# A change to a kernel

A Trainium2 kernel in Tile for eight cores. Each change is traced through the code before it is run; then its result is given, and at the end why.

## The inputs

From the reference program:

~~~python
D_MODEL = 1024
BATCH = 1
SEQ = 1024
DEPTH = 4
N_MIXERS = 3
BLOCK_Q = 128
EPS = 1e-6
GLA_HEADS = 4
GLA_KEY_DIM = D_MODEL // 2
GLA_VAL_DIM = D_MODEL
GLA_DK = GLA_KEY_DIM // GLA_HEADS
GLA_DV = GLA_VAL_DIM // GLA_HEADS
GLA_GATE_RANK = 16
GLA_GATE_NORMALIZER = 16.0
GLA_CHUNK = 64
GLA_IN = 2 * GLA_KEY_DIM + 2 * GLA_VAL_DIM + GLA_GATE_RANK
MLA_HEADS = 16
MLA_Q_RANK = 256
MLA_KV_RANK = 128
MLA_NOPE = 128
MLA_ROPE = 64
MLA_V = 128
MLA_WIDTH = MLA_HEADS * MLA_V
MLA_IN = MLA_Q_RANK + MLA_KV_RANK + MLA_ROPE + MLA_WIDTH
ROPE_THETA = 10000.0
SB_HEADS = 16
SB_HEAD_DIM = 64
SB_WIDTH = SB_HEADS * SB_HEAD_DIM
SB_IN = 4 * SB_WIDTH
N_GLA_LAYERS = (DEPTH + 2) // 3
N_MLA_LAYERS = (DEPTH + 1) // 3
N_SB_LAYERS = DEPTH // 3
kernel_name = "interleaved_gla_mla_stickbreaking_trunk"
_drawn_inputs = setup_float32
def setup_float32(seed: int = 0) -> dict:
    key = jax.random.key(0)
    ks = jax.random.split(key, 20)
    def w(k, shape, fan_in):
        return jax.random.normal(k, shape, jnp.float32) * (fan_in ** -0.5)
    def gain(k, shape):
        return 1.0 + 0.01 * jax.random.normal(k, shape, jnp.float32)
    nA, nB, nC = N_GLA_LAYERS, N_MLA_LAYERS, N_SB_LAYERS
    return {
        "x": jax.random.normal(ks[0], (BATCH, SEQ, D_MODEL), jnp.float32),
        "norm_g": gain(ks[1], (DEPTH, D_MODEL)),
        "final_g": gain(ks[2], (D_MODEL,)),
        "gla_w_in": w(ks[3], (nA, D_MODEL, GLA_IN), D_MODEL),
        "gla_w_gate2": w(ks[4], (nA, GLA_GATE_RANK, GLA_KEY_DIM), GLA_GATE_RANK),
        "gla_b_gate": 0.1 * jax.random.normal(ks[5], (nA, GLA_KEY_DIM), jnp.float32),
        "gla_norm_g": gain(ks[6], (nA, GLA_DV)),
        "gla_w_out": w(ks[7], (nA, GLA_VAL_DIM, D_MODEL), GLA_VAL_DIM),
        "mla_w_in": w(ks[8], (nB, D_MODEL, MLA_IN), D_MODEL),
        "mla_q_norm_g": gain(ks[9], (nB, MLA_Q_RANK)),
        "mla_kv_norm_g": gain(ks[10], (nB, MLA_KV_RANK)),
        "mla_w_uq": w(ks[11], (nB, MLA_Q_RANK, MLA_HEADS * (MLA_NOPE + MLA_ROPE)), MLA_Q_RANK),
        "mla_w_ukv": w(ks[12], (nB, MLA_KV_RANK, MLA_HEADS * (MLA_NOPE + MLA_V)), MLA_KV_RANK),
        "mla_w_out": w(ks[13], (nB, MLA_WIDTH, D_MODEL), MLA_WIDTH),
        "sb_w_in": w(ks[14], (nC, D_MODEL, SB_IN), D_MODEL),
        "sb_w_out": w(ks[15], (nC, SB_WIDTH, D_MODEL), SB_WIDTH),
    }
def setup_float32(seed=0):
    import zlib
    import numpy as np
    out = dict(_drawn_inputs(seed))
    spreads = {}
    factors = {'norm_g': 2.99,
     'final_g': 5.568,
     'gla_norm_g': 6.571,
     'mla_q_norm_g': 8.0,
     'mla_kv_norm_g': 8.0}
    for name, (base, spread) in spreads.items():
        noise = np.random.default_rng([zlib.crc32(name.encode()), seed]).standard_normal(out[name].shape)
        drawn = base * np.exp(spread * noise) if base else spread * noise
        out[name] = __import__('jax').numpy.asarray(drawn.astype(out[name].dtype))
    for name, factor in factors.items():
        out[name] = (out[name] * factor).astype(out[name].dtype)
    return out
def setup_inputs():
    return {k: jnp.asarray(v).astype(jnp.bfloat16) for k, v in setup_float32(0).items()}
~~~

## The kernel

This version passes the check below. Parts that the changes do not touch are left out, as marked.

~~~python
import contextlib
import numpy as np
import ml_dtypes
import concourse.bass as bass
from concourse import mybir
from concourse.libnrt import PhysicalAddress, get_dma_mask_from_physical
from concourse.replica_groups import logical_to_physical_core_id
DT = mybir.dt.bfloat16
H = mybir.dt.float16
F32 = mybir.dt.float32
AF = mybir.ActivationFunctionType
ALU = mybir.AluOpType
AX = mybir.AxisListType
G8 = [list(range(8))]
MESH = ("core_a", "core_b", "hbm")
EPS = 1e-6
# ... lines 17 to 52 left out
class K:
    pass
# ... lines 55 to 64 left out
def _build(tc, nc, ins, out, wp, ap, kp):
# ... lines 66 to 70 left out
    pid = nc.sync.partition_id()
    cur = K()
    @contextlib.contextmanager
    def banks(n1, n2, ns=0):
        with tc.psum_pool(name="ps", bufs=1, reuse_waits="tile") as pp:
            cur.pp, cur.n1, cur.n2, cur.ns = pp, n1, n2, ns
            yield
    def b1(shape, dt=F32):
        return cur.pp.tile(shape, dt, name="b1", tag="b1", bufs=cur.n1)
# ... lines 80 to 94 left out
    ident, _, m1, cm, mla_neg, sb_neg, ntri, nones, mend = (cst[:, 128 * i:128 * i + 128] for i in range(9))
    m2 = cst[:, 1152:1160]
    ident16, hident, xident, oident = (cst16[:, 128 * i:128 * i + 128] for i in range(4))
# ... lines 98 to 112 left out
    gB = [None] * 5
    def load_gain(i):
        src = ins["norm_g"][i:i + 1, :] if i < 4 else ins["final_g"][:].unsqueeze(0)
        t = wp.tile([128, 1024], DT, name="gain", tag="gain", bufs=2)
        (nc.sync.dma_start if i == 0 else wload)(out=t[:], in_=src.to_broadcast([128, 1024]))
        gB[i] = t
    def s2(i, shape, dt=DT):
        return kp.tile(shape, dt, name=f"s2_{i}", tag=f"s2_{i}", bufs=1)
    g0row = wp.tile([128, 1024], DT, name="gain", tag="gain", bufs=2)[0:1, :]
# ... lines 122 to 133 left out
        w.part = [None] * 4
# ... lines 135 to 144 left out
    def load_gla_out(w, j, tag_out):
        w.out = wp.tile([128, 8, 1024], DT, name="gla_out", tag=tag_out)
# ... lines 147 to 149 left out
    def load_mla():
        w = K()
        win = ins["mla_w_in"][0].rearrange("(k p) n -> p k n", p=128)
        w.lat = wp.tile([128, 8, 512], DT, name="mla_lat", tag="mla_lat")
        for k in range(0, 8, 2):
            wload(out=w.lat[:, k:k + 2, 0:448], in_=win[:, k:k + 2, 0:448])
        w.uq = wp.tile([128, 2, 384], DT, name="mla_uq")
        wload(out=w.uq[:], in_=ins["mla_w_uq"][0].rearrange("(k p) n -> p k n", p=128))
        w.ukv = wp.tile([128, 512], DT, name="mla_ukv")
# ... lines 159 to 161 left out
        w.tok = wp.tile([128, 128], H, name="tabtok")
        nc.sync.dma_start(out=w.tok[:], in_=d_tok[bass.ds(pid * 128, 128), :])
        w.tab = wp.tile([128, 2048], H, name="tabt")
        wload(out=w.tab[:], in_=d_tabt[:, :])
        w.g = []
        for i in range(2):
            t = wp.tile([128, 8, 1024], DT, name=f"mla_g{i}", tag=f"slotC{i}")
# ... lines 169 to 172 left out
            w.g.append(t)
        w.out = []
        wo = ins["mla_w_out"][0].rearrange("(k p) n -> p k n", p=128)
        for i in range(8):
            t = wp.tile([128, 2, 1024], DT, name=f"mla_out{i}", tag=f"slotD{i}")
            for k in range(2):
                wload(out=t[:, k], in_=wo[:, 2 * i + k])
            w.out.append(t)
        return w
    def mla_swaps(w):
        nc.gpsimd.tensor_copy(w.lat[:, :, 448:480], w.lat[:, :, 416:448])
        nc.gpsimd.tensor_copy(w.lat[:, :, 480:512], w.lat[:, :, 384:416])
        w.qr = wp.tile([128, 2, 128], DT, name="mla_qr")
        w.qs = wp.tile([128, 2, 128], DT, name="mla_qs")
        for h in range(2):
            o = 192 * h + 128
            nc.gpsimd.tensor_copy(w.qr[:, :, 64 * h:64 * h + 64], w.uq[:, :, o:o + 64])
            nc.gpsimd.tensor_copy(w.qs[:, :, 64 * h:64 * h + 32], w.uq[:, :, o + 32:o + 64])
            nc.gpsimd.tensor_copy(w.qs[:, :, 64 * h + 32:64 * h + 64], w.uq[:, :, o:o + 32])
    sbw = ins["sb_w_in"][0].rearrange("(k p) n -> p k n", p=128)
    def load_sb_qkv(w):
        def cols(dst, lo, n):
            st = 1024 // n
            for k in range(0, 8, st):
                wload(out=dst[:, k:k + st], in_=sbw[:, k:k + st, lo:lo + n])
        w.k = wp.tile([128, 8, 1024], DT, name="sb_k", tag="gla_w2")
        cols(w.k, 1024, 1024)
        w.q = wp.tile([128, 8, 1024], DT, name="sb_q", tag="gla_w3")
        cols(w.q, 0, 1024)
        w.v = []
        for i in range(2):
            w.v.append(wp.tile([128, 8, 512], DT, name=f"sb_v{i}", tag=f"gla_w{i}"))
            cols(w.v[i], 2048 + 512 * i, 512)
    def load_sb_g(w):
        w.g = wp.tile([128, 8, 1024], DT, name="sb_g", tag="slotC0")
        for k in range(8):
            wload(out=w.g[:, k], in_=sbw[:, k, 3072:4096])
    def load_sb_out(w):
        w.out = wp.tile([128, 8, 1024], DT, name="sb_out", tag="slotB")
# ... lines 212 to 214 left out
    wg0 = K()
    load_gla(0, wg0)
    load_gla_out(wg0, 0, "slotB")
    cfg.depth = 3
    load_gain(1)
    wm = load_mla()
    ws = K()
# ... lines 222 to 230 stand in the diff
    def warm(n):
        p = b1([128, 512])
# ... lines 233 to 244 stand in the diff
            if gain is None:
                gain = self.gb[:, sl]
            if add is not None:
                nc.vector.tensor_tensor(out=x[:, sl], in0=x[:, sl], in1=add, op=ALU.add)
# ... lines 249 to 281 stand in the diff
            m = min(4, n - c)
            pt = b1([128, m, 128], H)
            for i in range(m):
                nc.tensor.transpose(pt[:, i], src[:, 128 * (c + i):128 * (c + i) + 128], ident16)
            if c % 8 == 0:
# ... lines 287 to 355 stand in the diff
        cq = s2(0, [128, 4, 128], F32)
        em = s2(1, [128, 4, 128], F32)
        ep = s2(2, [128, 4, 128], F32)
        pkv = [b1([128, 2, 256]) for _ in range(2)]
        for h in range(4):
            nc.tensor.matmul(pkv[h // 2][:, h % 2], kdec[:, 128 * h:128 * h + 128], v[:, 256 * h:256 * h + 256],
# ... lines 362 to 370 stand in the diff
        pkT, pqT = b1([128, 4, 128]), b1([128, 4, 128])
        for i, p in ((1, pkT), (0, pqT)):
            for h in range(4):
                for k in range(8):
                    nc.tensor.matmul(p[:, h], w.part[i][:, k, 128 * h:128 * h + 128], hT[:, k],
                                     start=k == 0, stop=k == 7)
        kf = s2(16, [128, 4, 128], F32)
        nc.vector.tensor_tensor(out=kf[:], in0=pkT[:], in1=em[:], op=ALU.mult)
        khi = s2(0, [128, 2, 4, 128])
        klo = s2(17, [128, 2, 4, 128])
        nc.scalar.copy(khi[:, 0], kf[:])
        kx = s2(12, [128, 2, 4, 64], H)
# ... lines 383 to 389 stand in the diff
            for e in range(2):
                sl = slice(64 * e, 64 * e + 64)
                nc.vector.scalar_tensor_tensor(out=snd2[:, r, sl], in0=snd2[:, r - 1, sl],
                                               scalar=rcv[:, r - 1, 64:65], in1=rcvb[:, r - 1, sl],
                                               op0=ALU.mult, op1=ALU.add)
            if r == 4:
                nc.vector.scalar_tensor_tensor(out=qf[:], in0=pqT[:], scalar=128.0 ** -0.5, in1=ep[:],
                                               op0=ALU.mult, op1=ALU.mult)
# ... lines 398 to 406 stand in the diff
                                in0=qf[:].rearrange("p h (e t) -> p h e t", e=2),
# ... lines 408 to 431 stand in the diff
                sl = slice(64 * e, 64 * e + 64)
                trip = [(khi, khi), (klo, khi), (khi, klo)]
                for i, (ka, qa) in enumerate(trip):
                    nc.tensor.matmul(pat[sl, h, sl], ka[:, 0, h, sl], qa[:, 1, h, sl], start=i == 0, stop=i == 2)
        for h in range(4):
            nc.tensor.matmul(pat[0:64, h, 64:128], kx[:, 0, h], kx[:, 1, h], start=True, stop=True)
        nc.scalar.copy(at[0:64, :, 64:128], pat[0:64, :, 64:128])
        for e in range(2):
# ... lines 440 to 446 stand in the diff
            nc.tensor.matmul(p, at[:, h], v[:, 256 * h:256 * h + 256], start=True, stop=False)
            nc.tensor.matmul(p, qt[:, h], sin[:, 2 * h:2 * h + 2].rearrange("p a b -> p (a b)"),
                             start=False, stop=True)
        gssq = kp.tile([128, 4], F32, name="gssq", tag="gssq")
        junk = kp.tile([128, 256], DT, name="gjunk", tag="gjunk", bufs=1)
# ... lines 452 to 486 stand in the diff
            for k in range(8):
                nc.tensor.matmul(pg[:, i], wgt[:, k, 128 * (c + i):128 * (c + i) + 128], hT[:, k],
                                 start=k == 0, stop=k == 7)
        th = s2(11 + (c // 4) % 2, [128, 4, 128], H)
        nc.scalar.activation(th[:], pg[:], AF.Tanh, scale=0.5)
        def end():
# ... lines 493 to 506 stand in the diff
        ssq = kp.tile([128, 2], F32, name="lssq", tag="lssq")
        sgT = [s2(15 + i, [128, 8, 128], H) for i in range(2)]
        pga = b1([128, 4, 128])
        def gate_a(m):
            for k in range(8):
                nc.tensor.matmul(pga[:, m], w.g[0][:, k, 128 * m:128 * m + 128], hT[:, k], start=k == 0, stop=k == 7)
        def lat_T(a):
            pt = b2([128, 2, 128], H)
            for i in range(2):
                o = 256 * a + 128 * i
                nc.tensor.transpose(pt[:, i], lat[:, o:o + 128], ident16)
            if a:
                nc.scalar.copy(lsnd[:, 2:4], pt[:])
            else:
# ... lines 521 to 534 stand in the diff
        lat_T(1)
        gate_a(1)
# ... lines 537 to 548 stand in the diff
        g_end = gate_T(hT, w.g[0], 4, sgT[0][:, 4:8])
        lt = latT[:].rearrange("p k r t -> p k (r t)")
        qn = [s2(h, [128, 1024], H) for h in range(2)]
        kn = [s2(2 + h, [128, 1024], H) for h in range(2)]
        qr = [s2(4, [128, 1024], H), s2(17, [128, 1024], H)]
# ... lines 554 to 557 left out
        def kproj(h):
# ... lines 559 to 562 left out
            nc.scalar.copy(kn[h][:], p[:])
        def vproj(c):
            p = b2([128, 4, 256])
            for i in range(4):
                nc.tensor.matmul(p[:, i].rearrange("p (h x) -> p h x", h=2),
                                 lt[:, 2, 512 * c + 128 * i:512 * c + 128 * i + 128], wv, start=True, stop=True)
            if c:
                nc.vector.tensor_copy(vv[c][:], p[:])
            else:
                nc.scalar.copy(vv[c][:], p[:])
        def qproj(h):
# ... lines 574 to 578 left out
            nc.scalar.mul(qn[h][:], p[:], 192.0 ** -0.5)
        def qrope(c):
# ... lines 581 to 583 left out
            for dst, wt, off in ((ta, w.qr, 0), (tb, w.qs, 1024)):
                p = b1([128, 512])
                for k in range(2):
                    nc.tensor.matmul(p[:], wt[:, k], lt[:, k, sl], start=k == 0, stop=k == 1)
                nc.vector.tensor_tensor(out=dst[:], in0=p[:], in1=w.tab[:, off + 512 * c:off + 512 * c + 512], op=ALU.mult)
            for h in range(2):
                hs = slice(64 * h, 64 * h + 64)
                nc.vector.tensor_tensor(out=qr[h][hs, sl], in0=ta[hs], in1=tb[hs], op=ALU.add)
        kproj(0)
        vproj(1)
        kproj(1)
        g_end()
        load_sb_g(ws)
        qrope(1)
        qproj(0)
        rec, osnds = [], []
        for h in range(2):
            osnds.append(s2(9 + 2 * h, [128, 8, 128], H))
            rec.append(s2(10 + 2 * h, [128, 8, 128], H))
        units = [(h, i) for h in range(2) for i in (7, 3, 6, 2, 5, 1, 4, 0)]
        NU = len(units)
        st = [K() for _ in units]
# ... lines 606 to 615 left out
        def rowmax(u):
            nk = 128 * (units[u][1] + 1)
            st[u].nb = kp.tile([128, 1], F32, name="nb", tag="nb", bufs=4)
            nc.vector.tensor_reduce(st[u].nb[:], st[u].ps[:, 0:nk], axis=AX.X, op=ALU.max, negate=True)
        def expu(u):
# ... lines 621 to 623 left out
            ls = st[u].ls = kp.tile([128, 1], F32, name="ls", tag="ls", bufs=4)
            nc.scalar.activation(st[u].pe[:, 0:nk], st[u].ps[:, 0:nk], AF.Exp, bias=st[u].nb[:], accum_out=ls[:])
        def diag(u):
            rc = kp.tile([128, 1], F32, name="rc", tag="rc", bufs=4)
            nc.vector.reciprocal(rc[:], st[u].ls[:])
            st[u].dg = kp.tile([128, 128], H, name="dg", tag="dg", bufs=4)
            nc.vector.tensor_scalar(st[u].dg[:], hident, rc[:], None, op0=ALU.mult)
        def ptrans(u):
            i = units[u][1]
            st[u].pt = []
            for c in range(0, i + 1, 4):
                m = min(4, i + 1 - c)
                p = b1([128, 4, 128])
                for jj in range(m):
                    nc.tensor.matmul(p[:, jj], st[u].pe[:, 128 * (c + jj):128 * (c + jj) + 128], st[u].dg[:],
                                     start=True, stop=True)
                st[u].pt.append((c, m, p))
            st[u].ptt = s2(7 + u % 2, [128, 8, 128], H)
            for c, m, p in st[u].pt:
                if c == 0:
                    nc.scalar.copy(st[u].ptt[:, c:c + m], p[:, 0:m])
                else:
                    nc.vector.tensor_copy(st[u].ptt[:, c:c + m], p[:, 0:m])
        def pv(u):
            h, i = units[u]
            pot = b1([128, 128])
# ... lines 650 to 652 left out
            if i >= 4:
                nc.scalar.copy(osnds[h][:, i], pot[:])
            else:
                nc.vector.tensor_copy(osnds[h][:, i], pot[:])
            if i == 0:
                with tc.collective(replica_groups=G8, shared_outs=[rec[h][:]], sems=1) as cc:
                    n = cc.remote_dma_broadcast_einops(rec[h][:], osnds[h][:], remote_sem=cc.sems[0],
                                                       rearrange="R p S t -> S p R t")
                    cc.wait_inc(cc.sems[0], n, acquire=[rec[h][:]])
        def gated(h):
            for i in range(2):
                nc.vector.tensor_tensor(out=rec[h][:, 4 * i:4 * i + 4], in0=rec[h][:, 4 * i:4 * i + 4],
                                        in1=sgT[i][:].rearrange("p (r h) t -> p r h t", h=2)[:, :, h], op=ALU.mult)
        def gate_1(m):
            pg = b1([128, 128])
            for k in range(8):
                nc.tensor.matmul(pg[:], w.g[1][:, k, 128 * m:128 * m + 128], hT[:, k], start=k == 0, stop=k == 7)
            th = kp.tile([128, 128], H, name="th1", tag="th1")
            def end():
                nc.scalar.activation(th[:], pg[:], AF.Tanh, scale=0.5)
                nc.vector.scalar_tensor_tensor(out=sgT[1][:, m], in0=th[:], scalar=1.0, in1=pg[:],
                                               op0=ALU.add, op1=ALU.mult)
# ... lines 675 to 678 left out
        vproj(0)
# ... lines 680 to 682 left out
        for u in range(NU + 2):
# ... lines 684 to 696 left out
            if 0 <= u - 2 < NU:
                pv(u - 2)
# ... lines 699 to 702 left out
                g_end()
        gated(0)
        return rec, gated
    def mla_out(w, rec, gated, gb):
        load_sb_out(ws)
# ... lines 708 to 735 stand in the diff
                nc.tensor.matmul(p[:], hT[:, k], w.v[c][:, k], start=k == 0, stop=k == 7)
            if ks[-1] == 7:
                nc.vector.tensor_copy(vsnd[:, 4 * c:4 * c + 4], p[:].rearrange("p (a b) -> p a b", a=4))
        pvg = b2([128, 2, 512])
        vproj(0, range(8), pvg[:, 0])
        kT, qT = rk[:].rearrange("p r t -> p (r t)"), rq[:].rearrange("p r t -> p (r t)")
        vv = rv
        sgT = s2(15, [128, 8, 128], H)
        sps = [[None] * 8 for _ in range(2)]
        acc = [[None] * 8 for _ in range(2)]
        for h in range(2):
            groups = [(0, 1), (2, 3, 4), (5, 6, 7)]
            for gi, g in enumerate(groups):
                n = sum(1024 - 128 * j for j in g)
                t = wp.tile([128, n], H, name=f"sp{h}{gi}", tag=f"slotD{4 + 2 * h + gi}") if gi < 2 else s2(h, [128, n], H)
# ... lines 751 to 754 left out
            for gi, g in enumerate([(0, 1), (2, 3, 4, 5, 6)]):
                n = sum(896 - 128 * j for j in g)
                t = wp.tile([128, n], H, name=f"acc{h}{gi}", tag=f"slotD{2 * h + gi}")
# ... lines 758 to 764 left out
        def scores(j, c, e, stop):
            pss = [b1([128, 512]) for _ in range(2)]
# ... lines 767 to 776 left out
        def gate_mm(m):
            if not pga:
                pga.append(b1([128, 512]))
            for k in range(8):
                nc.tensor.matmul(pga[0][:, 128 * m:128 * m + 128], w.g[:, k, 128 * m:128 * m + 128], hT[:, k],
                                 start=k == 0, stop=k == 7)
        fill = [lambda i=i: vproj(1, range(2 * i, 2 * i + 2), pvg[:, 1]) for i in range(4)]
        fill += [lambda m=m: gate_mm(m) for m in range(4)]
        for j in range(7, -1, -1):
            lo = 128 * j
            if j == 3:
                exchange(rv, vsnd)
                load_gla(1, wg1)
            for c, e in chunks(j):
                pss = scores(j, c, e, True)
                if fill:
                    fill.pop(0)()
                for h in range(2):
                    nc.scalar.activation(sps[h][j][:, c - lo:e - lo], pss[h][:, 0:e - c], AF.Softplus)
            if j < 7:
                for h in range(2):
                    nc.gpsimd.tensor_copy(acc[h][j][:, 0:128], sps[h][j + 1][:, 0:128])
                    if j < 6:
                        nc.vector.tensor_tensor(out=acc[h][j][:, 128:], in0=sps[h][j + 1][:, 128:],
                                                in1=acc[h][j + 1], op=ALU.add)
# ... lines 802 to 804 left out
        th = s2(12, [128, 4, 128], H)
# ... lines 806 to 820 left out
        def o_evac(c):
            nc.vector.tensor_scalar(osnd[:, 4 * c:4 * c + 4],
                                    pot[:, 512 * c:512 * c + 512].rearrange("p (a b) -> p a b", a=4),
                                    0.5, None, op0=ALU.mult)
        queue = [full_scores(*p) for p in pairs[:AHEAD]]
        for u, (j, c, e) in enumerate(pairs):
            pss = queue.pop(0)
# ... lines 828 to 830 left out
            if u == 0:
                nc.scalar.activation(th[:].rearrange("p a b -> p (a b)"), pga[0][:], AF.Tanh, scale=0.5)
                nc.vector.scalar_tensor_tensor(out=sgT[:, 0:4].rearrange("p a b -> p (a b)"),
                                               in0=th[:].rearrange("p a b -> p (a b)"), scalar=1.0, in1=pga[0][:],
                                               op0=ALU.add, op1=ALU.mult)
            if u + AHEAD < len(pairs):
                queue.append(full_scores(*pairs[u + AHEAD]))
# ... lines 838 to 844 left out
        with tc.collective(replica_groups=G8, shared_outs=[orcv[:]], sems=1) as cc:
            n = cc.remote_dma_broadcast_einops(orcv[:], osnd[:], remote_sem=cc.sems[0], rearrange="R p S t -> S p R t")
            cc.wait_inc(cc.sems[0], n, acquire=[orcv[:]])
        gate_T(hT, w.g, 4, sgT[:, 4:8])()
        warm(6)
# ... lines 850 to 868 stand in the diff
    with banks(3, 2, 1):
        rec, gated = mla(nm, wm)
    with banks(8, 0):
        nm = mla_out(wm, rec, gated, gB[2])
    load_gain(4)
# ... lines 874 to 900 stand in the diff
~~~

## The check

Each version is built for the chip and then run in the instruction-level simulator with its race detector on. The run must end, and the outputs must be finite and agree with the reference within bounds. A version can fail by a data race, a semaphore race, a deadlock, NaN or inf, wrong values, a read of memory that it has not written, or a refusal by the build. The simulator fills memory that was never written with NaN and refuses most reads of bytes that still belong to an earlier tile. Tile gives a tile its slot at its first write; tiles of one tag take their slots in the order in which the code first writes them, while other ready work may be reordered; a deadlock over slots is found when the kernel is built. The race detector takes semaphore waits and drains, with what follows from them, as order. Queue order serves between TensorE's matmuls and transposes, except in the row-tile case below; on another engine it does not order a compute instruction's write after an earlier compute instruction's read, whatever the distance. It also counts as data races, when nothing orders them, two engines on one PSUM bank and 32-partition quadrant, reads included; two matmuls from different row tiles of one tiling mode into one bank and quadrant; and two Pool instructions in which different Q7 cores both read or both write the same 16 partitions, the cores being counted from each operand's start partition. A wait on an engine's compute instruction covers its earlier compute instructions. Most reads of SBUF or PSUM bytes last written under another tensor's name are refused, padding included.

## Change 1, to the kernel above

~~~diff
--- before.py
+++ after.py
@@ -222,9 +222,9 @@
     nhalf = ap.tile([128, 4], F32, name="nhalf")
     nc.vector.memset(nhalf[:], -0.5)
     SPL = [(0, 512), (512, 256), (768, 256)]
-    def rstd_of(ssq, n, width):
+    def rstd_of(ssq, n, width, eps=EPS):
         ms = kp.tile([128, n], F32, name="ms", tag="ms", bufs=4)
-        nc.vector.tensor_scalar(ms[:], ssq, 1.0 / width, EPS, op0=ALU.mult, op1=ALU.add)
+        nc.vector.tensor_scalar(ms[:], ssq, 1.0 / width, eps, op0=ALU.mult, op1=ALU.add)
         r = kp.tile([128, n], F32, name="rstd", tag="rstd", bufs=4)
         nc.gpsimd.tensor_tensor(out=r[:], in0=ms[:], in1=nhalf[:, 0:n], op=ALU.pow)
         return r
@@ -233,12 +233,14 @@
         for i in range(n):
             nc.tensor.matmul(p[:], ident16, cst16[:], start=i == 0, stop=i == n - 1)
     class Norm:
-        def __init__(self, gb):
+        def __init__(self, gb, slot=None):
             self.gb = gb
             self.ssq = kp.tile([128, 3], F32, name="ssq", tag="ssq")
             self.xg = kp.tile([128, 1024], H, name="xg", tag="xg", bufs=1)
             self.junk = kp.tile([128, 512], DT, name="junk", tag="junk", bufs=1)
             self.part = kp.tile([128, 1], F32, name="part", tag="part")
+            if slot is not None:
+                self.raw = s2(slot, [128, 8, 128], H)
         def piece(self, i, add, gain=None):
             o, n = SPL[i]
             sl = slice(o, o + n)
@@ -249,33 +251,50 @@
                 src = x[:, sl]
             else:
                 src = xb[:, sl]
-            nc.scalar.activation(self.junk[:, 0:n], src, AF.Square, accum_out=self.ssq[:, i:i + 1])
-            if i == 2:
-                nc.vector.scalar_tensor_tensor(out=self.part[:], in0=self.ssq[:, 0:1], scalar=1024.0 * EPS,
-                                               in1=self.ssq[:, 1:2], op0=ALU.add, op1=ALU.add)
+            nc.scalar.activation(self.junk[:, 0:n], src, AF.Square, scale=1.0 / 512, accum_out=self.ssq[:, i:i + 1])
             nc.vector.scalar_tensor_tensor(out=self.xg[:, sl], in0=src, scalar=0.0625, in1=gain,
                                            op0=ALU.mult, op1=ALU.mult)
+            if i == 2:
+                nc.vector.scalar_tensor_tensor(out=self.part[:], in0=self.ssq[:, 0:1], scalar=EPS / 256,
+                                               in1=self.ssq[:, 1:2], op0=ALU.add, op1=ALU.add)
+        def tr(self, i):
+            o, n = SPL[i]
+            c, m = o // 128, n // 128
+            pt = b1([128, m, 128], H)
+            for k in range(m):
+                nc.tensor.transpose(pt[:, k], self.xg[:, 128 * (c + k):128 * (c + k) + 128], ident16)
+            if i == 0:
+                nc.scalar.copy(self.raw[:, c:c + m], pt[:])
+            else:
+                nc.vector.tensor_copy(self.raw[:, c:c + m], pt[:])
+        def pieces(self, adds, gains=(None,) * 3):
+            self.piece(0, adds[0], gains[0])
+            self.piece(1, adds[1], gains[1])
+            if self.raw is not None:
+                self.tr(0)
+            self.piece(2, adds[2], gains[2])
+            if self.raw is not None:
+                self.tr(1)
+            self.rstd()
+        raw = None
         def rstd(self):
-            ms = kp.tile([128, 1], F32, name="ms", tag="ms", bufs=4)
-            nc.vector.tensor_tensor(out=ms[:], in0=self.ssq[:, 2:3], in1=self.part[:], op=ALU.add)
-            r = kp.tile([128, 1], F32, name="rstd", tag="rstd", bufs=4)
-            nc.gpsimd.tensor_tensor(out=r[:], in0=ms[:], in1=nhalf[:, 0:1], op=ALU.pow)
-            return r
-        def hT(self, n=6):
-            r = self.rstd()
-            warm(n)
-            dg = kp.tile([128, 128], H, name="ndg", tag="dg", bufs=4)
-            nc.vector.tensor_scalar(dg[:], xident, r[:], None, op0=ALU.mult)
+            self.ms = kp.tile([128, 1], F32, name="ms", tag="ms", bufs=4)
+            nc.vector.tensor_tensor(out=self.ms[:], in0=self.ssq[:, 2:3], in1=self.part[:], op=ALU.add)
+            self.r = kp.tile([128, 1], F32, name="nrstd", tag="nrstd")
+            nc.gpsimd.tensor_tensor(out=self.r[:], in0=self.ms[:], in1=nhalf[:, 0:1], op=ALU.pow)
+        def last(self):
+            self.tr(2)
+            self.dg = kp.tile([128, 128], H, name="ndg", tag="dg", bufs=4)
+            nc.vector.tensor_scalar(self.dg[:], ident16, self.r[:], None, op0=ALU.mult)
+        def rows(self):
+            p = b1([128, 128])
+            nc.tensor.matmul(p[:], ones[:], self.dg[:], start=True, stop=True)
+            rB = self.rB = ap.tile([128, 128], F32, name="rB", tag="rB")
+            nc.scalar.copy(rB[:], p[:])
             hT = kp.tile([128, 8, 128], H, name="hT", tag="hT")
-            for c in range(0, 8, 4):
-                pt = b1([128, 4, 128])
-                for i in range(4):
-                    nc.tensor.matmul(pt[:, i], self.xg[:, 128 * (c + i):128 * (c + i) + 128], dg[:],
-                                     start=True, stop=True)
-                if c == 0:
-                    nc.vector.tensor_copy(hT[:, c:c + 4], pt[:])
-                else:
-                    nc.scalar.copy(hT[:, c:c + 4], pt[:])
+            for c in (0, 4):
+                nc.gpsimd.tensor_tensor(out=hT[:, c:c + 4], in0=self.raw[:, c:c + 4],
+                                        in1=rB[:].unsqueeze(1).to_broadcast([128, 4, 128]), op=ALU.mult)
             return hT
     def transpose_to(dst, src, n):
         for c in range(0, n, 4):
@@ -287,69 +306,73 @@
                 nc.vector.tensor_copy(dst[:, c:c + m], pt[:])
             else:
                 nc.scalar.copy(dst[:, c:c + m], pt[:])
-    def out_proj(lhs, w, groups, gb):
+    def out_proj(lhs, w, groups, gb, slot):
         po = [b1([128, 512]) for _ in range(3)]
         last = groups[-1][-1]
         first = groups[0][0]
-        nm = Norm(gb)
+        nm = Norm(gb, slot)
         for ks in groups:
             for i, (o, n) in enumerate(SPL):
                 for k in ks:
                     nc.tensor.matmul(po[i][:, 0:n], lhs(k), w(k)[:, o:o + n], start=k == first, stop=k == last)
-        for i, (o, n) in enumerate(SPL):
-            nm.piece(i, po[i][:, 0:n])
+        nm.pieces([po[i][:, 0:n] for i, (o, n) in enumerate(SPL)])
         return nm
-    def gla(nm, w, gb, hook=None, nw=6):
+    def gla(nm, w, gb, early, slot, hook):
         alT = kp.tile([17, 128], H, name="alT", tag="alT", bufs=1)
         at = s2(14, [128, 4, 128], H)
         snd2 = s2(8, [128, 8, 128], H)
         nc.gpsimd.memset(alT[:], 1.0)
         nc.gpsimd.memset(at[64:128, :, 0:64], 0.0)
         nc.gpsimd.memset(snd2[:, 0], 0.0)
-        hT = nm.hT(nw)
+        rcv = s2(7, [128, 8, 65], F32)
+        sin = s2(9, [128, 8, 128], H)
+        coll = tc.collective(replica_groups=G8, shared_outs=[rcv[:], sin[:]], sems=2)
+        cc = coll.__enter__()
+        raw = nm.raw
+        pk = b1([128, 512])
+        def kmm(ks):
+            for k in ks:
+                nc.tensor.matmul(pk[:], raw[:, k], w.part[1][:, k], start=k == 0, stop=k == 7)
+        kmm(range(0, 6))
+        nm.last()
+        kmm(range(6, 8))
         pa = b1([16, 128])
         for k in range(8):
-            nc.tensor.matmul(pa[:], w.a[:, k], hT[:, k], start=k == 0, stop=k == 7)
-        nc.vector.tensor_copy(alT[0:16], pa[:])
-        pk = b1([128, 512])
-        for k in range(2):
-            nc.tensor.matmul(pk[:], hT[:, k], w.part[1][:, k], start=k == 0, stop=False)
+            nc.tensor.matmul(pa[:], w.a[:, k], raw[:, k], start=k == 0, stop=k == 7)
+        hT = nm.rows()
+        nc.vector.tensor_tensor(out=alT[0:16], in0=pa[:], in1=nm.rB[0:16], op=ALU.mult)
+        pv = [b1([128, 512]) for _ in range(2)]
+        v = s2(3, [128, 1024], H)
+        def vmm(c, ks):
+            for k in ks:
+                nc.tensor.matmul(pv[c][:], raw[:, k], w.part[2][:, k, 512 * c:512 * c + 512],
+                                 start=k == 0, stop=k == 7)
+            if ks[-1] == 7:
+                nc.scalar.activation(v[:, 512 * c:512 * c + 512], pv[c][:], AF.Copy, scale=nm.r[:])
+        vmm(0, range(0, 3))
         pz = b1([128, 512])
         nc.tensor.matmul(pz[:], alT[:], w.g2[:], start=True, stop=True)
         sp = s2(10, [128, 512], H)
         nc.scalar.activation(sp[:], pz[:], AF.Softplus, scale=-1.0)
-        for k in range(2, 8):
-            nc.tensor.matmul(pk[:], hT[:, k], w.part[1][:, k], start=False, stop=k == 7)
-        pv = [b1([128, 512]) for _ in range(2)]
-        v = s2(3, [128, 1024], H)
-        def vproj(c):
-            for k in range(8):
-                nc.tensor.matmul(pv[c][:], hT[:, k], w.part[2][:, k, 512 * c:512 * c + 512],
-                                 start=k == 0, stop=k == 7)
-            nc.scalar.copy(v[:, 512 * c:512 * c + 512], pv[c][:])
+        vmm(0, range(3, 7))
         pd = b1([128, 512])
-        for k in range(4):
-            nc.tensor.matmul(pv[0][:], hT[:, k], w.part[2][:, k, 0:512], start=k == 0, stop=False)
         nc.tensor.matmul(pd[:], mend, sp[:], start=True, stop=True)
         paux = b1([128, 4, 8])
         for h in range(4):
             nc.tensor.matmul(paux[:, h], sp[:, 128 * h:128 * h + 128], m2, start=True, stop=True)
-        for k in range(4, 8):
-            nc.tensor.matmul(pv[0][:], hT[:, k], w.part[2][:, k, 0:512], start=False, stop=k == 7)
         ed = s2(1, [128, 512], F32)
         nc.scalar.activation(ed[:], pd[:], AF.Exp)
         eaux = kp.tile([128, 4, 8], F32, name="eaux", tag="eaux", bufs=1)
         nc.scalar.activation(eaux[:], paux[:], AF.Exp)
         kdec = s2(11, [128, 512], H)
-        nc.vector.tensor_tensor(out=kdec[:], in0=pk[:], in1=ed[:], op=ALU.mult)
-        nc.scalar.copy(v[:, 0:512], pv[0][:])
+        nc.vector.scalar_tensor_tensor(out=kdec[:], in0=pk[:], scalar=nm.r[:], in1=ed[:], op0=ALU.mult, op1=ALU.mult)
+        vmm(0, range(7, 8))
         snd = s2(6, [128, 8, 65], F32)
-        rcv = s2(7, [128, 8, 65], F32)
         sndb, rcvb = snd.bitcast(H), rcv.bitcast(H)
         nc.vector.tensor_copy(
             snd[:, :, 64:65].rearrange("p (h e) o -> p h e o", e=2),
             eaux[:, :, 6:7].unsqueeze(2).to_broadcast([128, 4, 2, 1]))
-        vproj(1)
+        vmm(1, range(8))
         pc = b1([128, 4, 128])
         for h in range(4):
             nc.tensor.matmul(pc[:, h], sp[:, 128 * h:128 * h + 128], m1, start=True, stop=True)
@@ -362,9 +385,8 @@
                              start=True, stop=True)
         nc.vector.tensor_copy(sndb[:, 0:4, 0:128], pkv[0][:].rearrange("p h (e c) -> p (h e) c", e=2))
         nc.scalar.copy(sndb[:, 4:8, 0:128], pkv[1][:].rearrange("p h (e c) -> p (h e) c", e=2))
-        with tc.collective(replica_groups=G8, shared_outs=[rcv[:]], sems=1) as cc:
-            n = cc.remote_dma_broadcast_einops(rcv[:], snd[:], remote_sem=cc.sems[0], rearrange="R p S c -> S p R c")
-            cc.wait_inc(cc.sems[0], n, acquire=[rcv[:]])
+        n = cc.remote_dma_broadcast_einops(rcv[:], snd[:], remote_sem=cc.sems[0], rearrange="R p S c -> S p R c")
+        cc.wait_inc(cc.sems[0], n, acquire=[rcv[:]])
         nc.vector.tensor_scalar(cq[:], pc[:], 42.0, -42.0, op0=ALU.min, op1=ALU.max)
         nc.scalar.activation(em[:], cq[:], AF.Exp, scale=-1.0)
         nc.scalar.activation(ep[:], cq[:], AF.Exp)
@@ -383,7 +405,6 @@
         nc.gpsimd.tensor_tensor(out=kx[:, 0], in0=kf[:, :, 0:64],
                                 in1=eaux[:, :, 4:5].to_broadcast([128, 4, 64]), op=ALU.mult)
         nc.gpsimd.tensor_tensor(out=klo[:, 0], in0=kf[:], in1=khi[:, 0], op=ALU.subtract)
-        sin = s2(9, [128, 8, 128], H)
         qf = s2(1, [128, 4, 128], F32)
         nc.vector.tensor_copy(snd2[:, 1], rcvb[:, 0, 0:128])
         for r in range(2, 8):
@@ -398,9 +419,9 @@
                 nc.scalar.copy(khi[:, 1], qf[:])
                 nc.gpsimd.tensor_tensor(out=kx[:, 1], in0=qf[:, :, 64:128],
                                         in1=eaux[:, :, 5:6].to_broadcast([128, 4, 64]), op=ALU.mult)
-        with tc.collective(replica_groups=G8, shared_outs=[sin[:]], sems=1) as cc:
-            n = cc.remote_dma_broadcast_einops(sin[:], snd2[:], remote_sem=cc.sems[0], rearrange="R p S c -> S p R c")
-            cc.wait_inc(cc.sems[0], n, acquire=[sin[:]])
+        n = cc.remote_dma_broadcast_einops(sin[:], snd2[:], remote_sem=cc.sems[1], rearrange="R p S c -> S p R c")
+        cc.wait_inc(cc.sems[1], n, acquire=[sin[:]])
+        coll.__exit__(None, None, None)
         nc.vector.tensor_tensor(out=klo[:, 1], in0=qf[:], in1=khi[:, 1], op=ALU.subtract)
         qt = s2(15, [128, 4, 128], H)
         nc.gpsimd.tensor_tensor(out=qt[:].rearrange("p h (e t) -> p h e t", e=2),
@@ -408,24 +429,25 @@
                                 in1=eaux[:, :, 0:2].unsqueeze(3).to_broadcast([128, 4, 2, 64]), op=ALU.mult)
         sgT = s2(4, [128, 8, 128], H)
         pgs = {}
+        gates = []
         def gate(m0, n):
-            c = m0 // 4 * 4
-            if c not in pgs:
-                pgs[c] = b1([128, 4, 128])
             for m in range(m0, m0 + n):
+                c = m // 4 * 4
+                if c not in pgs:
+                    pgs[c] = b1([128, 4, 128])
                 for k in range(8):
                     nc.tensor.matmul(pgs[c][:, m - c], w.part[3][:, k, 128 * m:128 * m + 128], hT[:, k],
                                      start=k == 0, stop=k == 7)
-        def gate_act(c):
-            th = s2(5, [128, 4, 128], H) if c == 0 else s2(11, [128, 4, 128], H)
-            nc.scalar.activation(th[:], pgs[c][:], AF.Tanh, scale=0.5)
-            return th, pgs[c]
-        def gate_end(c, tp):
-            nc.vector.scalar_tensor_tensor(out=sgT[:, c:c + 4], in0=tp[0][:], scalar=1.0, in1=tp[1][:],
-                                           op0=ALU.add, op1=ALU.mult)
-        gate(0, 4)
-        g0 = gate_act(0)
-        gate(4, 2)
+                if m - c == 3:
+                    th = s2(5, [128, 4, 128], H) if c == 0 else s2(11, [128, 4, 128], H)
+                    nc.scalar.activation(th[:], pgs[c][:], AF.Tanh, scale=0.5)
+                    gates.append((c, th, pgs[c]))
+        def gate_ends():
+            while gates:
+                c, th, p = gates.pop(0)
+                nc.vector.scalar_tensor_tensor(out=sgT[:, c:c + 4], in0=th[:], scalar=1.0, in1=p[:],
+                                               op0=ALU.add, op1=ALU.mult)
+        gate(0, early)
         pat = b1([128, 4, 128])
         for h in range(4):
             for e in range(2):
@@ -440,7 +462,8 @@
             sl = slice(64 * e, 64 * e + 64)
             nc.vector.tensor_tensor(out=at[sl, :, sl], in0=pat[sl, :, sl],
                                     in1=cm[sl, sl].unsqueeze(1).to_broadcast([64, 4, 64]), op=ALU.mult)
-        gate(6, 2)
+        done = max(early + 1, 2)
+        gate(early, done - early)
         po = [b1([128, 2, 256]) for _ in range(2)]
         for h in range(4):
             p = po[h // 2][:, h % 2]
@@ -452,35 +475,38 @@
         og = s2(2, [128, 1024], H)
         ogT = kp.tile([128, 8, 128], H, name="ogT", tag="hT")
         rs = []
-        gate_end(0, g0)
-        g4 = gate_act(4)
         def og_of(b):
             nc.vector.scalar_tensor_tensor(out=og[:, 512 * b:512 * b + 512].rearrange("p (a c) -> p a c", a=2),
                                            in0=po[b][:], scalar=0.0625,
                                            in1=w.gn[:].unsqueeze(1).to_broadcast([128, 2, 256]),
                                            op0=ALU.mult, op1=ALU.mult)
-        for b in range(2):
+        def squares(b):
             for h in (2 * b, 2 * b + 1):
                 nc.scalar.activation(junk[:], po[b][:, h % 2], AF.Square, accum_out=gssq[:, h:h + 1])
+        dgs = []
+        def diags(b):
+            for h in (0, 1):
+                dg = kp.tile([128, 128], H, name="odg", tag="dg", bufs=4)
+                nc.vector.tensor_scalar(dg[:], oident, rs[b][:, h:h + 1], None, op0=ALU.mult)
+                dgs.append(dg)
+        squares(0)
         og_of(1)
         rs.append(rstd_of(gssq[:, 0:2], 2, 256.0))
+        squares(1)
         og_of(0)
         rs.append(rstd_of(gssq[:, 2:4], 2, 256.0))
-        gate_end(4, g4)
-        dgs = []
-        for h in range(4):
-            dg = kp.tile([128, 128], H, name="odg", tag="dg", bufs=4)
-            nc.vector.tensor_scalar(dg[:], oident, rs[h // 2][:, h % 2:h % 2 + 1], None, op0=ALU.mult)
-            dgs.append(dg)
-        if hook:
-            hook()
-        warm(4)
+        hook()
+        gate(done, 8 - done)
+        diags(0)
+        diags(1)
+        gate_ends()
+        warm(3)
         pts = [b1([128, 4, 128]) for _ in range(2)]
         for k in range(8):
             nc.tensor.matmul(pts[k // 4][:, k % 4], og[:, 128 * k:128 * k + 128], dgs[k // 2][:], start=True, stop=True)
         for b in range(2):
             nc.vector.tensor_tensor(out=ogT[:, 4 * b:4 * b + 4], in0=pts[b][:], in1=sgT[:, 4 * b:4 * b + 4], op=ALU.mult)
-        return out_proj(lambda k: ogT[:, k], lambda k: w.out[:, k], [list(range(8))], gb)
+        return out_proj(lambda k: ogT[:, k], lambda k: w.out[:, k], [list(range(8))], gb, slot)
     def gate_T(hT, wgt, c, dst):
         pg = b1([128, 4, 128])
         for i in range(4):
@@ -493,14 +519,23 @@
             nc.vector.scalar_tensor_tensor(out=dst, in0=th[:], scalar=1.0, in1=pg[:], op0=ALU.add, op1=ALU.mult)
         return end
     def mla(nm, w):
-        hT = nm.hT()
-        latT = wp.tile([128, 4, 8, 128], H, name="latT", tag="slotB")
+        latT = wp.tile([128, 4, 8, 128], H, name="latT", tag="gla_w1")
+        coll = tc.collective(replica_groups=G8, shared_outs=[latT[:]], sems=2)
+        cc = coll.__enter__()
         lat = kp.tile([128, 512], H, name="lat", tag="s2_7", bufs=1)
         lsnd = kp.tile([128, 4, 128], H, name="lsnd", tag="s2_8", bufs=1)
         plA, plB = b1([128, 256]), b1([128, 256])
-        for p, o in ((plA, 256), (plB, 0)):
-            for k in range(8):
-                nc.tensor.matmul(p[:], hT[:, k], w.lat[:, k, o:o + 256], start=k == 0, stop=k == 7)
+        def lmm(p, o, ks):
+            for k in ks:
+                nc.tensor.matmul(p[:], nm.raw[:, k], w.lat[:, k, o:o + 256], start=k == 0, stop=k == 7)
+        lmm(plA, 256, range(0, 6))
+        lmm(plB, 0, range(0, 2))
+        nm.last()
+        lmm(plA, 256, range(6, 8))
+        lmm(plB, 0, range(2, 8))
+        epx = kp.tile([128, 1], F32, name="epx", tag="epx")
+        nc.vector.tensor_scalar(epx[:], nm.ms[:], EPS, None, op0=ALU.mult)
+        hT = nm.rows()
         junk = kp.tile([128, 256], DT, name="gjunk", tag="gjunk", bufs=1)
         t1 = kp.tile([128, 64], F32, name="t1", tag="t1", bufs=1)
         t2 = kp.tile([128, 64], F32, name="t2", tag="t2", bufs=1)
@@ -521,14 +556,15 @@
                 nc.vector.tensor_copy(lsnd[:, 0:2], pt[:])
         nc.scalar.activation(junk[:, 0:128], plA[:, 0:128], AF.Square, accum_out=ssq[:, 1:2])
         nc.scalar.activation(junk[:], plB[:], AF.Square, accum_out=ssq[:, 0:1])
-        rA = rstd_of(ssq[:, 1:2], 1, 128.0)
-        nc.vector.tensor_tensor(out=t1[:], in0=plA[:, 128:192], in1=w.tok[:, 0:64], op=ALU.mult)
-        nc.vector.tensor_tensor(out=t2[:], in0=plA[:, 192:256], in1=w.tok[:, 64:128], op=ALU.mult)
+        rA = rstd_of(ssq[:, 1:2], 1, 128.0, epx[:])
+        for t, o in ((t1, 0), (t2, 64)):
+            nc.vector.scalar_tensor_tensor(out=t[:], in0=plA[:, 128 + o:192 + o], scalar=nm.r[:], in1=w.tok[:, o:o + 64],
+                                           op0=ALU.mult, op1=ALU.mult)
         for i in range(2):
             nc.vector.tensor_tensor(out=lat[:, 384 + 64 * i:448 + 64 * i], in0=t1[:], in1=t2[:], op=ALU.add)
         nc.vector.scalar_tensor_tensor(out=lat[:, 256:384], in0=plA[:, 0:128], scalar=rA[:], in1=w.gkv[:],
                                        op0=ALU.mult, op1=ALU.mult)
-        rB = rstd_of(ssq[:, 0:1], 1, 256.0)
+        rB = rstd_of(ssq[:, 0:1], 1, 256.0, epx[:])
         nc.vector.scalar_tensor_tensor(out=lat[:, 0:256], in0=plB[:], scalar=rB[:], in1=w.gq[:],
                                        op0=ALU.mult, op1=ALU.mult)
         gate_a(0)
@@ -537,12 +573,12 @@
         gate_a(2)
         lat_T(0)
         gate_a(3)
-        with tc.collective(replica_groups=G8, shared_outs=[latT[:]], sems=2) as cc:
-            for i in (1, 0):
-                n = cc.remote_dma_broadcast_einops(latT[:, 2 * i:2 * i + 2], lsnd[:, 2 * i:2 * i + 2],
-                                                   remote_sem=cc.sems[i], repeat="R p k t -> S p k R t")
-            for i in (1, 0):
-                cc.wait_inc(cc.sems[i], n, acquire=[latT[:, 2 * i:2 * i + 2]])
+        for i in (1, 0):
+            n = cc.remote_dma_broadcast_einops(latT[:, 2 * i:2 * i + 2], lsnd[:, 2 * i:2 * i + 2],
+                                               remote_sem=cc.sems[i], repeat="R p k t -> S p k R t")
+        for i in (1, 0):
+            cc.wait_inc(cc.sems[i], n, acquire=[latT[:, 2 * i:2 * i + 2]])
+        coll.__exit__(None, None, None)
         th = s2(11, [128, 4, 128], H)
         nc.scalar.activation(th[:], pga[:], AF.Tanh, scale=0.5)
         nc.vector.scalar_tensor_tensor(out=sgT[0][:, 0:4], in0=th[:], scalar=1.0, in1=pga[:], op0=ALU.add, op1=ALU.mult)
@@ -708,28 +744,45 @@
         load_gla_out(wg1, 1, "slotC1")
         gated(1)
         ks = [2 * r + h for h in range(2) for r in range(8)]
-        return out_proj(lambda k: rec[k % 2][:, k // 2], lambda k: w.out[k // 2][:, k % 2], [ks[:8], ks[8:]], gb)
+        return out_proj(lambda k: rec[k % 2][:, k // 2], lambda k: w.out[k // 2][:, k % 2], [ks[:8], ks[8:]], gb, 9)
     def sbk(nm, w, gb):
-        hT = nm.hT()
         rk, rq, rv = s2(3, [128, 8, 128], H), s2(2, [128, 8, 128], H), s2(13, [128, 8, 128], H)
         def exchange(dst, src):
             with tc.collective(replica_groups=G8, shared_outs=[dst[:]], sems=1) as cc:
                 n = cc.remote_dma_broadcast_einops(dst[:], src[:], remote_sem=cc.sems[0], rearrange="R p S t -> S p R t")
                 cc.wait_inc(cc.sems[0], n, acquire=[dst[:]])
         preload(AF.Softplus)
-        for dst, wt, tag, scale in ((rk, w.k, 4, 1.0), (rq, w.q, 14, 0.125)):
-            snd = s2(tag, [128, 8, 128], H)
-            for c in (0, 4):
-                p = b1([128, 4, 128])
-                for i in range(4):
-                    for k in range(8):
-                        nc.tensor.matmul(p[:, i], wt[:, k, 128 * (c + i):128 * (c + i) + 128], hT[:, k],
-                                         start=k == 0, stop=k == 7)
-                if c == 0:
-                    nc.scalar.mul(snd[:, c:c + 4], p[:], scale)
-                else:
-                    nc.vector.tensor_scalar(snd[:, c:c + 4], p[:], scale, None, op0=ALU.mult)
-            exchange(dst, snd)
+        snd = s2(4, [128, 8, 128], H)
+        pks = [b1([128, 4, 128]) for _ in range(2)]
+        def kmm(i, ks):
+            for k in ks:
+                nc.tensor.matmul(pks[i // 4][:, i % 4], w.k[:, k, 128 * i:128 * i + 128], nm.raw[:, k],
+                                 start=k == 0, stop=k == 7)
+        kmm(0, range(0, 6))
+        nm.last()
+        kmm(0, range(6, 8))
+        for i in range(1, 5):
+            kmm(i, range(8))
+        hT = nm.rows()
+        for c in (0, 4):
+            nc.vector.tensor_tensor(out=snd[:, c:c + 4], in0=pks[c // 4][:],
+                                    in1=nm.rB[:].unsqueeze(1).to_broadcast([128, 4, 128]), op=ALU.mult)
+            if c == 0:
+                for i in range(5, 8):
+                    kmm(i, range(8))
+        exchange(rk, snd)
+        snd = s2(14, [128, 8, 128], H)
+        for c in (0, 4):
+            p = b1([128, 4, 128])
+            for i in range(4):
+                for k in range(8):
+                    nc.tensor.matmul(p[:, i], w.q[:, k, 128 * (c + i):128 * (c + i) + 128], hT[:, k],
+                                     start=k == 0, stop=k == 7)
+            if c == 0:
+                nc.scalar.mul(snd[:, c:c + 4], p[:], 0.125)
+            else:
+                nc.vector.tensor_scalar(snd[:, c:c + 4], p[:], 0.125, None, op0=ALU.mult)
+        exchange(rq, snd)
         vsnd = s2(16, [128, 8, 128], H)
         def vproj(c, ks, p):
             for k in ks:
@@ -850,19 +903,18 @@
         ogT = kp.tile([128, 8, 128], H, name="sogT", tag="hT")
         for c in (0, 4):
             nc.vector.tensor_tensor(out=ogT[:, c:c + 4], in0=orcv[:, c:c + 4], in1=sgT[:, c:c + 4], op=ALU.mult)
-        return out_proj(lambda k: ogT[:, k], lambda k: w.out[:, k], [list(range(8))], gb)
+        return out_proj(lambda k: ogT[:, k], lambda k: w.out[:, k], [list(range(8))], gb, 13)
     with banks(8, 0):
-        ones = ap.tile([1, 128], DT, name="ones")
+        ones = ap.tile([128, 128], H, name="ones")
         nc.vector.memset(ones[:], 1.0)
         gp = [b1([128, 512]) for _ in range(2)]
         for c in range(2):
-            nc.tensor.matmul(gp[c][:], ones[:], g0row[:, 512 * c:512 * c + 512], start=True, stop=True)
-        nm = Norm(None)
-        for i, (o, n) in enumerate(SPL):
-            nm.piece(i, None, gp[o // 512][:, o % 512:o % 512 + n])
+            nc.tensor.matmul(gp[c][:], ones[0:1], g0row[:, 512 * c:512 * c + 512], start=True, stop=True)
+        nm = Norm(None, 13)
+        nm.pieces([None] * 3, [gp[o // 512][:, o % 512:o % 512 + n] for o, n in SPL])
         nc.gpsimd.tensor_copy(x[:], xb[:])
         load_gain(2)
-        nm = gla(nm, wg0, gB[1], lambda: mla_swaps(wm), 7)
+        nm = gla(nm, wg0, gB[1], 0, 9, lambda: mla_swaps(wm))
     load_gain(3)
     load_sb_qkv(ws)
     wg1 = K()
@@ -874,27 +926,31 @@
     with banks(6, 1):
         nm = sbk(nm, ws, gB[3])
     preload(AF.Softplus)
-    with banks(8, 0):
-        nm = gla(nm, wg1, gB[4])
-    r = nm.rstd()
-    y = kp.tile([128, 1024], DT, name="y", tag="h", bufs=1)
-    nc.vector.tensor_scalar(y[:], nm.xg[:], r[:], 512.0, op0=ALU.mult, op1=ALU.mult)
     NP = 4
     w = 1024 // NP
-    ya = [wp.tile([128, 8, w], DT, name=f"ya{i}", tag=f"slotD{i}") for i in range(NP)]
-    with tc.collective(replica_groups=G8, shared_outs=[t[:] for t in ya], sems=NP) as cc:
-        for arm in tc.SwitchCoreId([mybir.EngineType.Pool], n=512):
-            rank = arm.logical % 8
-            chip = arm.logical - rank
-            phys = [logical_to_physical_core_id(chip + r, arm.node_id_4) for r in range(8)]
-            masks = [get_dma_mask_from_physical(p, phys[0]) for p in phys]
-            to = PhysicalAddress.from_phys(phys[0], node_id=arm.node_id_4)
+    ya = []
+    fin = K()
+    def open_final():
+        ya.extend(wp.tile([128, 8, w], DT, name=f"ya{i}", tag=f"slotD{i}") for i in range(NP))
+        fin.coll = tc.collective(replica_groups=G8, shared_outs=[t[:] for t in ya], sems=NP)
+        fin.cc = fin.coll.__enter__()
+    with banks(8, 0):
+        nm = gla(nm, wg1, gB[4], 4, None, open_final)
+    y = kp.tile([128, 1024], DT, name="y", tag="h", bufs=1)
+    nc.vector.tensor_scalar(y[:], nm.xg[:], nm.r[:], None, op0=ALU.mult)
+    for arm in tc.SwitchCoreId([mybir.EngineType.Pool], n=512):
+        rank = arm.logical % 8
+        chip = arm.logical - rank
+        phys = [logical_to_physical_core_id(chip + r, arm.node_id_4) for r in range(8)]
+        masks = [get_dma_mask_from_physical(p, phys[0]) for p in phys]
+        to = PhysicalAddress.from_phys(phys[0], node_id=arm.node_id_4)
+        for i in range(NP):
+            fin.cc.remote_dma(ya[i][:, rank], y[:, w * i:w * i + w], remote_sem=fin.cc.sems[i], pid=to.pnc,
+                              routing_id=to.rid, dma_engine_mask=masks[rank])
+        if rank == 0:
             for i in range(NP):
-                cc.remote_dma(ya[i][:, rank], y[:, w * i:w * i + w], remote_sem=cc.sems[i], pid=to.pnc,
-                              routing_id=to.rid, dma_engine_mask=masks[rank])
-            if rank == 0:
-                for i in range(NP):
-                    cc.wait_inc(cc.sems[i], sum(bin(m).count("1") for m in masks), acquire=[ya[i][:]])
+                fin.cc.wait_inc(fin.cc.sems[i], sum(bin(m).count("1") for m in masks), acquire=[ya[i][:]])
+    fin.coll.__exit__(None, None, None)
     with tc.If(pid == 0):
         for i in range(NP):
             nc.sync.dma_start(out=out[0].rearrange("(r p) c -> p r c", p=128)[:, :, w * i:w * i + w], in_=ya[i][:])
~~~

### Trace

1. The diff, hunk by hunk.
 - `rstd_of`: a new operand `eps`, a float or an AP.
 - `Norm`: the square is scaled by 1/512, `part` uses EPS/256, new `tr`, `pieces`, `last`, `rows`; new tags `nrstd`, `rB`; `raw` in `s2_<slot>`; b1 banks for `pt` and `p`.
 - `out_proj`: passes `slot`, calls `pieces`.
 - `gla`: one collective with two semaphores over `rcv` (s2_7) and `sin` (s2_9), opened early; projections read `raw`; gates reordered; `hook` always called.
 - `mla`: `latT` moves from tag `slotB` to tag `gla_w1`; collective opened at the top; projections from `raw`; `epx`.
 - `mla_out`, `sbk`: raw slots 9 and 13; K projection from `raw`.
 - Tail: `ones` is [128, 128] fp16; `open_final` opens the last collective inside the second `gla`; `y` loses the 512.

2. Scaling. Is the norm still the same number? `scale=1.0 / 512` squares to 1/262144, and 1024·EPS/262144 = EPS/256, the new scalar. So ms is the old ms over 512², and r is 512 times the old r. The diagonal now uses `ident16`, and `y` drops its 512. With the 0.0625 in `xg`, 0.0625·512/32 = 1. These agree for an `xident` of 512; its fill is left out, but the old `y` line carries the same 512.

3. `epx`. The latents are now unscaled, q = r·raw. The wanted factor is raw·(mean(raw²) + EPS/r²)^-0.5, and 1/r² = ms, so `nm.ms[:], EPS` multiplied is right. `rstd_of` then gets an immediate and a [128, 1] fp32 pointer; the VectorE page of the Trainium skill allows a scalar operand of either kind. The rope part, linear in r, is multiplied by `nm.r[:]` in t1 and t2.

4. Orientation of r. `pk`, `pv`, `plA` and `plB` have `raw[:, k]` as stationary operand, so tokens lie on partitions and the [128, 1] `nm.r` fits. `pa` and `pks` have tokens on the free dimension and are multiplied by `nm.rB`. `rows` forms `ones` transposed times diag(r), so out[m, n] = r[n] on every partition. `rB` is written by `nc.scalar.copy` before the Pool products read it, and Pool reads SBUF only: `raw` and `rB`. Legal.

5. Order inside `Norm`. `pieces` runs piece 0, 1, tr 0, piece 2, tr 1, rstd; `last` runs tr 2. SPL gives chunks 0–3, 4–5, 6–7. In `gla`, `kmm(range(0, 6))` reads chunks 0–5 before `last`, and `kmm(range(6, 8))` chunks 6–7 after it. `lmm` and sbk's `kmm` split likewise. No chunk is read before it is written.

6. v in `gla`. First trip `vmm(0, range(0, 3))` has start at k = 0; then range(3, 7); then range(7, 8) with stop and evacuation. One start and one stop per bank; `pv[0]` and `pv[1]` are separate tiles. Clean.

7. PSUM in `mla`, banks(3, 2, 1). b1 has three slots: `plA`, `plB`, then `pt` of tr 2, then `p` of `rows` in the slot of `pt` after its copy, then `pga` after `rB` is copied. The matmuls on plA and plB need `raw` only, so no cycle arises. sbk has six slots for two `pks`, one `pt`, one `p`. Also free.

8. raw slots. Tag s2_13 serves the first norm and the sbk output; s2_9 the first gla output and the mla output. In `mla`, `osnds[0]` also takes s2_9, first written in `pv`, after `rows` has read `raw` for the last time. In `mla_out`, `raw` takes s2_9 after the send of `osnds[0]`. In `sbk`, `rv` has s2_13 and its readers come before the output projection that writes the new `raw`. No printed cycle.

9. The tag of `latT`. Who else uses `gla_w1`? `load_sb_qkv` has `tag=f"gla_w{i}"` for `w.v`, with i = 1 giving `sb_v1`, [128, 8, 512] bf16 = 8192 bytes per partition. `latT` is 4·8·128·2 = 8192 bytes as well. Sizes fit; lifetimes are the question.

10. The order of first writes. The bottom of the kernel calls `load_gain(3)`, then `load_sb_qkv(ws)`, and afterwards `rec, gated = mla(nm, wm)`. So `cols(w.v[1], 2560, 512)` writes `sb_v1` before anything writes `latT`. Tiles of one tag get their slots in the order of first writes: the first GLA's weight (if its omitted tag is this one), `sb_v1`, `latT`.

11. When is `sb_v1` released? Its readers are `nc.tensor.matmul(p[:], hT[:, k], w.v[c][:, k], ...)` with c = 1. These are run from `fill` inside `sbk`, with `vproj(1, range(2 * i, 2 * i + 2), pvg[:, 1])`, i = 0 to 3. The last release therefore needs `hT` of sbk, formed from `mla_out`'s norm.

12. What does `mla_out` need? It multiplies `rec`, received from `osnds`, which come from scores over `kn` and `qn`, projected from `lt`, a view of `latT`. So: `latT` waits for the slot of `sb_v1`; `sb_v1` waits for sbk's vproj(1); that waits for `hT`; that waits for `mla`; that waits for `latT`. A closed cycle if the tag has one slot. Under `slotB` the earlier tenant was `wg0.out` and the next `sb_out`, loaded in `mla_out`, so no cycle was there.

13. Has `gla_w1` perhaps two slots? The creation of `wp` and the part tiles of `load_gla` are left out. The printed `gla_w1` tiles give no `bufs`, whereas `gain` asks for 2 explicitly. A default of two can be tested against space: gla_w0 and gla_w1 are 8 KiB each, gla_w2, gla_w3, slotB, slotC0 and slotC1 16 KiB each, and eight slotD tags 4 KiB each. That is 16 + 80 + 32 = 128 KiB at one slot and 256 KiB at two. The SBUF page of the Trainium skill gives 224 KiB per partition, about 208 usable. A default of two cannot fit, so the default is one. Nothing printed suggests another `bufs` on the left-out part tile.

14. Could the scheduler reorder around it? The load of `sb_v1` depends on no compute of `mla` or `sbk`, and it takes its turn before `latT` in tag order. No reordering lets `latT` go first.

15. Remaining places. `open_final` claims slotD0–3 within the second `gla`, after the GLA collective has exited; their tenants `acc` belong to sbk, already finished by data dependence. `rcv` and `sin` are claimed before the second GLA's first matmul, with the previous tenants upstream of that GLA's input. `hook()` is always a callable: a lambda, then `open_final`. With `slot=None` the class attribute `raw = None` skips `tr`, and `last` is not called after the final norm.

16. Weighing. The arithmetic, operands and PSUM order hold. The one fault found is certain on every schedule: `latT` in `gla_w1` queues behind `sb_v1`, which cannot be released until `latT` has been used. Slot cycles are found when the kernel is built, before any value is produced. The forecast is a deadlock at build.

Verdict before the run: it deadlocks (chance of passing: 5 in 100).

### Result

The version deadlocked.

~~~text
concourse.bass_interp.DeadlockException: Deadlock detected!
Tile latT_723 (needed by I-724, InstRemoteDMABroadcastHostgenTriggerAnt from kernel.py::524) is waiting for a slot of tag 'gla_w1' of pool 'wts' (bufs=1); all of that tag's slots are held by sb_v1_715.
Tile sb_g_891 (needed by I-892, InstDMACopy from kernel.py::102) is waiting for a slot of tag 'slotC0' of pool 'wts' (bufs=1); all of that tag's slots are held by mla_g0_184.
If the tiles on a line above must be live at the same time, raise bufs= for their tag or give some of them another tag.
Core 0, ins I-725, InstRegisterAlu from kernel.py::524 deadlocked waiting for instruction I-724, InstRemoteDMABroadcastHostgenTriggerAnt from kernel.py::524 to start in instruction I-725
Core 0, ins I-759, InstTensorTensor from kernel.py::296 deadlocked waiting for instruction I-725, InstRegisterAlu from kernel.py::524 to start in instruction I-759
Core 0, ins I-760, InstTensorTensor from kernel.py::296 deadlocked waiting for instruction I-759, InstTensorTensor from kernel.py::296 to start in instruction I-760
Core 0, ins I-773, InstTensorTensor from kernel.py::229 deadlocked waiting for instruction I-760, InstTensorTensor from kernel.py::296 to start in instruction I-773
Core 0, ins I-778, InstTensorScalarPtr from kernel.py::565 deadlocked waiting for instruction I-773, InstTensorTensor from kernel.py::229 to complete in instruction I-778
Core 0, ins I-780, InstTensorScalarPtr from kernel.py::227 deadlocked waiting for instruction I-778, InstTensorScalarPtr from kernel.py::565 to start in instruction I-780
Core 0, ins I-782, InstTensorTensor from kernel.py::229 deadlocked waiting for instruction I-780, InstTensorScalarPtr from kernel.py::227 to complete in instruction I-782
Core 0, ins I-782, InstTensorTensor from kernel.py::229 deadlocked waiting for instruction I-773, InstTensorTensor from kernel.py::229 to start in instruction I-782
[cut]
~~~

## Trying a fix

Steps 9 to 14 found this: latT_723, needed by I-724, waits for 'gla_w1' (bufs=1), held by sb_v1_715. The slotC0 line, sb_g_891 behind mla_g0_184, follows. `latT` needs a slot outside that cycle; `slotB` supplies one, since wg0.out is finished before this norm.

~~~diff
--- before.py
+++ after.py
@@ -520,5 +520,5 @@
         return end
     def mla(nm, w):
-        latT = wp.tile([128, 4, 8, 128], H, name="latT", tag="gla_w1")
+        latT = wp.tile([128, 4, 8, 128], H, name="latT", tag="slotB")
         coll = tc.collective(replica_groups=G8, shared_outs=[latT[:]], sems=2)
         cc = coll.__enter__()
~~~

In slotB the order is wg0.out, latT, sb_out, each released upstream of the next, so the early opening of the collective stays without a cycle. The tile of 8192 bytes fits the 16 KiB slot and adds no space. What remains is a fault that the deadlock hid: the interplay of early collectives, raw tiles, PSUM slots or rounding later in the kernel. The trace found none there, so a pass is likely. Chance of passing: 82 in 100.

The patched version passed the check.

The run confirms that no cycle over slots remains and that the early collectives, raw tiles and PSUM use meet the check; the patched version was not run on a chip. The patch cures the fault. It gives up the move of `latT` to `gla_w1`, so its slot again waits for `wg0.out`. The forecast's "What remains is a fault that the deadlock hid" names a risk only: the run showed none.

## Why change 1 failed

Tiles of a tag with one slot take it in the order of their first writes, so a tile may not stand behind one that has a reader depending on it. `load_sb_qkv(ws)` is called before `mla`, which put such a tile, `sb_v1`, ahead of `latT`. Before the change `latT` had tag `slotB`, between `wg0.out` and `sb_out`, whose load is written in `mla_out`; there the same place of the call did no harm.

On a chip. The build stops while the instructions are being ordered, so no program exists and nothing reaches a chip.

The trace in hindsight. Steps 9 to 12 decided it, and they hold. The last sentence of step 12, that `slotB` had no cycle, is what the patched version rests on, and its pass agrees.

Step 13 rested on left-out lines for the slot count and got one slot from a space sum; the sum recounts to 16 + 80 + 32 = 128 KiB, doubled 256, and the message settles one slot.

Step 5 holds, since `last` stands before the reads of chunks 6 and 7.

Steps 7, 8 and 15 dealt with other places; the patched version keeps all those lines, and its pass agrees with them. The second waiting tile, `sb_g` on `slotC0`, was not foreseen; it is likely a consequence, and it needed no mending of its own.

To carry over. When a tile moves to another tag with one slot, list that tag's tiles in the order of their first writes and check that no use of an earlier tile depends on a later tile; a prefetch written ahead of the moved tile closes such a ring when a reader of the prefetched tile depends on the moved one.
